# A change to a kernel

A Trainium2 kernel in Tile. Each change is traced through the code before it is run; then its result is given, and at the end why.

## The inputs

From the reference program:

~~~python
D_MODEL = 1024
BATCH = 1
SEQ = 2048
DEPTH = 1
GRID_W = 64
CTX_LEN = 256
N_MIXERS = 2
N_A_LAYERS = (DEPTH + N_MIXERS - 1) // N_MIXERS
N_B_LAYERS = DEPTH // N_MIXERS
EPS = 1e-6
HG_EXPAND = 128
HG_HEADS = D_MODEL // HG_EXPAND
HG_DK = HG_EXPAND
HG_DV = D_MODEL // HG_HEADS
HG_F = HG_HEADS * HG_DK
CHUNK = 64
D_RNN = D_MODEL
LRU_BLOCKS = 4
LRU_BW = D_RNN // LRU_BLOCKS
LRU_CONV_W = 4
LRU_C = 8.0
D_FF = 2816
FFN_CONV_W = 3
kernel_name = "hybrid_hgrn2_rglru_convffn_prefix_dit"
_drawn_inputs = setup_inputs
def setup_inputs(seed: int = 0) -> dict:
    key = jax.random.key(seed)
    ks = iter(jax.random.split(key, 32))
    nrm = lambda shape, s: jax.random.normal(next(ks), shape, jnp.float32) * s
    D = D_MODEL
    a0 = jax.random.uniform(next(ks), (N_B_LAYERS, 2, D_RNN), jnp.float32, 0.9, 0.999)
    sig = a0 ** (1.0 / LRU_C)
    lam = jnp.log(sig) - jnp.log1p(-sig)
    return {
        "x": nrm((BATCH, SEQ, D), 1.0),
        "c": nrm((BATCH, D), 1.0),
        "ctx": nrm((BATCH, CTX_LEN, D), 1.0),
        "c_ctx": nrm((D,), 1.0),
        "w_ada": nrm((DEPTH, D, 6 * D), D ** -0.5),
        "b_ada": nrm((DEPTH, 6 * D), 0.02),
        "norm_g": 1.0 + nrm((DEPTH, 2, D), 0.02),
        "hg_w_in": nrm((N_A_LAYERS, D, 5 * D), D ** -0.5),
        "hg_lb_logits": nrm((N_A_LAYERS + 1, 2, HG_F), 0.1),
        "hg_gnorm": 1.0 + nrm((N_A_LAYERS, HG_DV), 0.02),
        "hg_w_out": nrm((N_A_LAYERS, D, D), D ** -0.5),
        "lru_w_in": nrm((N_B_LAYERS, D, 2 * D_RNN), D ** -0.5),
        "lru_conv_w": nrm((N_B_LAYERS, LRU_CONV_W, D_RNN), LRU_CONV_W ** -0.5),
        "lru_conv_b": nrm((N_B_LAYERS, D_RNN), 0.02),
        "lru_wa": nrm((N_B_LAYERS, 2, LRU_BLOCKS, LRU_BW, LRU_BW), LRU_BW ** -0.5),
        "lru_ba": nrm((N_B_LAYERS, 2, D_RNN), 0.02),
        "lru_wx": nrm((N_B_LAYERS, 2, LRU_BLOCKS, LRU_BW, LRU_BW), LRU_BW ** -0.5),
        "lru_bx": nrm((N_B_LAYERS, 2, D_RNN), 0.02),
        "lru_lambda": lam,
        "lru_w_out": nrm((N_B_LAYERS, D_RNN, D), D_RNN ** -0.5),
        "ffn_w_up": nrm((DEPTH, D, 2 * D_FF), D ** -0.5),
        "ffn_conv_w": nrm((DEPTH, FFN_CONV_W, 2 * D_FF), FFN_CONV_W ** -0.5),
        "ffn_conv_b": nrm((DEPTH, 2 * D_FF), 0.02),
        "ffn_w_down": nrm((DEPTH, D_FF, D), D_FF ** -0.5),
        "final_g": 1.0 + nrm((D,), 0.02),
    }
def setup_inputs(seed=0):
    import zlib
    import numpy as np
    out = dict(_drawn_inputs(seed))
    spreads = {}
    factors = {'ctx': 8.0,
     'c_ctx': 6.804,
     'norm_g': 3.368,
     'hg_lb_logits': 8.0,
     'hg_gnorm': 4.748,
     'ffn_conv_b': 5.261,
     'final_g': 2.82}
    for name, (base, spread) in spreads.items():
        noise = np.random.default_rng([zlib.crc32(name.encode()), seed]).standard_normal(out[name].shape)
        drawn = base * np.exp(spread * noise) if base else spread * noise
        out[name] = __import__('jax').numpy.asarray(drawn.astype(out[name].dtype))
    for name, factor in factors.items():
        out[name] = (out[name] * factor).astype(out[name].dtype)
    return out
~~~

## The kernel

This version passes the check below. Parts that the changes do not touch are left out, as marked.

~~~python
import heapq
import numpy as np
from contextlib import ExitStack, contextmanager
import concourse.bass as bass
import concourse.tile as tile
import concourse.bacc as bacc
from concourse import mybir
from concourse.bass_utils import run_bass_kernel_spmd
F32 = mybir.dt.float32
F32R = mybir.dt.float32r
BF16 = mybir.dt.bfloat16
U32 = mybir.dt.uint32
AF = mybir.ActivationFunctionType
OP = mybir.AluOpType
AX = mybir.AxisListType
PSUM = bass.MemoryType.PSUM
DRAM = bass.MemoryType.DRAM
D = 1024
T = 2048
TC = 256
NH = 8
KT = 8
# ... lines 23 to 26 left out
HALF = T // 2
HT = NT // 2
# ... lines 29 to 32 left out
UT = 4
NS = 4 * UT
SEG = 33
def body(ctx, tc, a, out):
    nc = tc.nc
    pe, act, dve, pool, sp = nc.tensor, nc.scalar, nc.vector, nc.gpsimd, nc.sync
    cst = ctx.enter_context(tc.tile_pool(name="cst", bufs=1))
    dr = ctx.enter_context(tc.tile_pool(name="dr", bufs=1, space=DRAM))
# ... lines 41 to 51 left out
    def small(name, shape=(128, 8), dt=F32):
        return cst.tile(list(shape), dt, name=name)
# ... lines 54 to 59 left out
    def split(h, l, src):
        i = act.activation(h, src, AF.Copy)
        j = dve.tensor_tensor(l, src, h.bitcast(F32), OP.subtract)
        return i.ins, j.ins
    @contextmanager
    def behind_of(pair):
        with tc.issue_after(pair[0]), tc.issue_after(pair[1]):
            yield
# ... lines 68 to 73 left out
    def pool_(stack, name, bufs=1, **kw):
# ... lines 75 to 81 left out
        squared.append(act.activation(junk, xt, AF.Square, accum_out=ss).ins)
# ... lines 83 to 90 left out
    def normalize(xt, junk, stp, after=()):
# ... lines 92 to 136 left out
    cv_d = [dr.tile([128, 2, 2, 128], F32, name=f"cv{i}") for i in range(NH // 2)]
# ... lines 138 to 140 left out
    w_d = [[dr.tile([128, 2 * D], F32, name=f"w{h}{ty}") for ty in (1, 2)] for h in range(NH)]
# ... lines 142 to 149 left out
    def ticking():
        clock, agenda, asked = [0], [], []
        def at(when, f):
            heapq.heappush(agenda, (when, len(asked), f))
            asked.append(when)
# ... lines 155 to 157 left out
        def tick():
            clock[0] += 1
            run(clock[0])
        return clock, at, run, tick
    class Blocks:
        def __init__(self, ring, eng=pool):
            self.ring, self.w, self.eng = ring, {}, eng
# ... lines 165 to 168 left out
        def sums(self, eng, s1, s2):
# ... lines 170 to 172 left out
            self.src.update(S1=s1, S2=s2)
# ... lines 174 to 181 left out
        def split(self, n, w=None):
            if n in self.w:
                return
            if n == "S3" and n not in self.src:
                self.sum3(self.eng)
            if n == "S4" and n not in self.src:
                self.sum4("S2", self.eng)
            if w is None:
                w = self.ring()
            self.w[n] = w
            return split(w[:, 0], w[:, 1], self.src[n])
# ... lines 193 to 198 left out
    def early():
# ... lines 200 to 209 left out
        clock, at, run, tick = ticking()
        def ring():
# ... lines 212 to 218 left out
        def half_tile(tag, bufs, name=None):
            return pb.tile([128, UT, 128], F32, name=name or tag, tag=tag, bufs=bufs)
        def flat(x):
            return x.rearrange("p a b -> p (a b)")
# ... lines 223 to 232 left out
        def turn_tok(tp, ts, ks):
            for i, k in enumerate(ks):
                for j, t in enumerate(ts):
                    pe.transpose(tp[:, i, j], staged[t][:, k * 128:(k + 1) * 128], ident)
        silv = sil.rearrange("p (two k) -> p k two", two=2)
        silp = flat(half_tile("out", 4, "silp"))[:, 0:KT * 32].rearrange("p (k n) -> p k n", k=KT)
# ... lines 239 to 247 left out
        vb = [Blocks(ring) for _ in range(4)]
        def raw_v(p):
            raw = []
            for i in range(2):
# ... lines 252 to 255 left out
                sp.dma_start(r, a["w_in"][2 * p + i, 3])
# ... lines 257 to 286 left out
        with tc.issue_after(squared[-1]):
            made = vb[0].split("A11")
        m2 = flat(half_tile("out", 4, "m2"))
# ... lines 290 to 306 left out
        def split_ctx(g):
            b = cxt[:, g // 2, :, :, 2 * (g % 2):2 * (g % 2) + 2]
            return split(b[:, :, 0], b[:, :, 1], hmc[g].rearrange("p k s n -> p s k n"))
        made = evict_ctx(0)
        for f, g in ((evict_ctx, 1), (split_ctx, 0), (evict_ctx, 2), (split_ctx, 1),
                     (vb[0].split, "A12"), (evict_ctx, 3), (split_ctx, 2), (split_ctx, 3)):
# ... lines 313 to 326 left out
        def w_aside(p):
            for i, n in enumerate(("A21", "A22")):
                then(vb[p].split, n, aside[:, 2 * (p == 1) + i])
        def w_main(p):
            for n in ("A11", "A12"):
                if n not in vb[p].w:
                    then(vb[p].split, n, aside[:, 2 + (n == "A12")] if p == 3 else None)
# ... lines 334 to 337 left out
        def unit0(k):
# ... lines 339 to 343 left out
            return split(b[:, :, 0], b[:, :, 1], hm)
        hm1 = {}
        def unit1(k):
# ... lines 347 to 350 left out
            if k >= 4:
                b = block(1, 1)[:, :, :, k % 4]
                return split(b[:, :, 0], b[:, :, 1], hm)
            b = lp.tile([128, UT, 2, 128], F32R, name="stg", tag="stg", bufs=1)
            made = split(b[:, :, 0], b[:, :, 1], hm)
# ... lines 356 to 368 left out
        def put_split(n, j, src):
            split(rhs[n][:, :, 0, j], rhs[n][:, :, 1, j], src)
        def context_row(p, i, z):
            for kh, n in enumerate(("A21", "A22") if i else ("A11", "A12")):
                w = vb[p].w[n]
                for k in range(4):
                    h, l = [cxt[:, kh, :, x, k] for x in range(2)]
                    first, last = kh == k == 0, kh == 1 and k == 3
                    pe.matmul(z, w[:, 0, k], h, start=first, stop=False, skip_group_check=True)
# ... lines 378 to 380 left out
        def turned_out(o, dst, after=8):
# ... lines 382 to 387 left out
            at(clock[0] + after, turn)
# ... lines 389 to 395 left out
        for k in range(KT):
            at(clock[0] + 38 + 4 * k, lambda k=k: then(unit0, k))
        for p in range(4):
# ... lines 399 to 405 left out
            if p == 2:
                at(clock[0] + 4, lambda: norms(range(HT + UT, HT + UT + 2)))
                at(clock[0] + 14, lambda: norms(range(HT + UT + 2, NT)))
# ... lines 409 to 414 left out
        c0 = clock[0]
# ... lines 416 to 423 left out
        def finished(g, p, i, u, o, z=None):
            h, t0 = p.h + i, HT * g + UT * u
            if p.ty != 3:
                act.activation(o, o if z is None else z, AF.Silu)
                sp.dma_start(stashed(t0, UT, 3, h) if p.ty else q_d[h][t0 // UT], o)
            else:
                if z is not None:
                    act.activation(o, z, AF.Copy)
                turned_out(o, v_d[h][t0 // UT])
# ... lines 433 to 459 left out
        def raw_tiles(x):
            if not x:
                return [p.tile([128, 2, 4, 128], F32, name="raw", tag=tag, bufs=2 if p is rawp else 1)
# ... lines 463 to 466 left out
        def load_raws(pairs, x):
            tiles = raw_tiles(x) if isinstance(x, bool) else [raw_tiles(True)[i] for i in x]
            for p in pairs:
                p.raws([tiles.pop(0) for _ in range(2)])
                for i, r in enumerate(p.raw):
                    sp.dma_start(r.rearrange("p i k n -> p (i k n)"), a["w_in"][p.h + i, p.ty])
        class Heads(Blocks):
            def __init__(self, ty, h, eng):
                super().__init__(ring, eng)
                self.ty, self.h, self.z, self.summed = ty, h, {}, False
            def first_half(self, tile):
                sp.dma_start(tile, a["w_in"][self.h, self.ty])
                self.src = dict(zip(("A11", "A12"), (tile.rearrange("p (i k n) -> p i k n", i=2, k=4)[:, i]
                                                     for i in range(2))))
            def prepare(self, n):
# ... lines 482 to 486 left out
                self.split(LEFT[n])
        todo = []
        vs = [Heads(3, 2 * i, dve) for i in range(4)]
        for p, b in zip(vs, vb):
            p.w.update({n: b.w[n] for n in ("A11", "A12")})
# ... lines 492 to 495 left out
        for i in (0, 2):
            todo += [(1, p, n) for n in ("B11", "B21") for p in vs[i:i + 2]]
        todo += [(1, p, n) for n in ("B11", "B21") for p in gs[0:2]]
        todo.append((1, gs[2], "B11"))
        loads = {len(todo) - 5: (vs[0:2], False)}
        todo += [(1, p, n) for n in FACTORS[2:] for p in vs[0:2]]
        todo.insert(-9, (1, gs[2], "B21"))
        loads[len(todo) - 11] = [gs[2]], (0, 1)
        loads[len(todo) - 10] = [vs[2]], (2, 3)
        todo += [(1, gs[2], n) for n in FACTORS[2:]]
        loads[len(todo) - 4] = [vs[3]], (0, 1)
        todo += [(1, p, n) for n in FACTORS[2:] for p in vs[2:4]]
        loads[len(todo) - 6] = gs[0:2], False
        todo += [(1, p, n) for n in FACTORS[2:] for p in gs[0:2]]
        qs = [Heads(0, h, dve) for h in range(0, NH, 2)]
        loads[len(todo) - 9] = qs[0:2], True
        todo += [(1, p, n) for n in FACTORS for p in qs[0:2]]
        loads[len(todo) - 12] = qs[2:4], False
        todo += [(1, p, n) for n in FACTORS for p in qs[2:4]]
        turn_over = len(todo)
        for i, (ty, h) in enumerate(((3, 0), (3, 4), (4, 0), (4, 4), (0, 0), (0, 4))):
            both = [Heads(ty, h, pool), Heads(ty, h + 2, pool)]
            loads[len(todo) - 12] = both, i % 2 == 0
            todo += [(0, p, n) for n in FACTORS for p in both]
        last_use = {}
        for i, (g, p, n) in enumerate(todo):
# ... lines 522 to 538 left out
        def side_tokens(j, now):
# ... lines 540 to 549 left out
            def load():
                for u in range(2):
                    t = UT * u + j
                    sp.dma_start(xs[u], a["x"][t * 128:(t + 1) * 128])
# ... lines 554 to 570 left out
            load()
            at(now, norm)
            for i, (u, g) in enumerate(((0, 0), (0, 1), (1, 0), (1, 1))):
# ... lines 574 to 578 left out
        spare = []
        def spare_raw():
            if not spare:
                spare.extend([hq.tile([128, 4, D], F32, name="spare", tag="cxt", bufs=1), 0])
            spare[1] += 1
            return spare[0][:, (spare[1] - 1) % 4]
        def ada_rest():
            def load(n):
                i, k = divmod(n, KT)
                raw = spare_raw()
                sp.dma_start(raw, a["w_ada"][k * 128:(k + 1) * 128, (2 + i) * D:(3 + i) * D])
                return raw
            ahead = [load(n) for n in range(2)]
            yield
            for i in range(4):
                acc_ = lp.tile([128, D], F32, name="acc", tag="stg", bufs=1)
                for k in range(KT):
                    raw = ahead.pop(0)
                    s_ = sil[:, k:k + 1]
                    if k:
                        dve.scalar_tensor_tensor(acc_, raw, s_, acc_, OP.mult, OP.add)
                    else:
                        dve.tensor_scalar(acc_, raw, s_, None, OP.mult)
                    if k == KT - 1:
                        row = spare_raw()[:, 0:256]
                    if KT * i + k + 2 < 4 * KT:
                        ahead.append(load(KT * i + k + 2))
                    yield
                z = ps.tile([128, 256], F32, name="z", tag="tr")
                for n in range(4):
                    pe.matmul(z[32 * n:32 * n + 8], ones, acc_[:, n * 256:(n + 1) * 256],
                              start=True, stop=True, skip_group_check=True)
                for n in range(4):
# ... lines 612 to 618 stand in the diff
                factor_raw.extend([hq.tile([128, 2, UT, 4, 128], F32, name="fraw", tag="cxt", bufs=1), 0])
            raw = factor_raw[0][:, factor_raw[1] % 2]
            factor_raw[1] += 1
            i, kh = [(i, p.index(n)) for i, p in enumerate(PARTS) if n in p][0]
            sp.dma_start(raw, part_d[i][:, :, 4 * kh:4 * kh + 4])
            f = into()
            for j in range(UT):
                at(clock[0] + 9 + j, lambda j=j: split(f[:, j, 0], f[:, j, 1], raw[:, j]))
            return f
        def next_factor(n):
            rhs[n] = load_factor(n, lambda: factor_tile(n))
        LOOK = 4
        ready = 0
        for i, (g, p, n) in enumerate(todo):
            if i == 4:
                for kk in PLAIN:
                    if PLAIN[kk] != "B12":
                        rhs[PLAIN[kk]] = block(*kk)
# ... lines 637 to 644 stand in the diff
                g_, p_, n_ = todo[ready]
                p_.prepare(n_)
                ready += 1
            product(g, p, n)
            if last_use[g, n] == i:
                if g == 0 and n == "T2":
                    for _ in rest:
                        pass
                    factor_raw.clear()
                if g == 1:
                    next_factor(n)
                elif n == "T2":
                    tok.clear()
                    tok.update({kk: rhs[m] for kk, m in PLAIN.items() if m in rhs})
                    load_factor("B12", lambda: block(1, 0))
        run(1 << 30)
        ce.close()
        l0, l1 = vec[:, V_LB:V_LB + 16], vec[:, V_LB + 16:V_LB + 32]
# ... lines 663 to 672 left out
        dve.reciprocal(mx, mx)
# ... lines 674 to 687 left out
    def heads_core(kq, o_, t, oi_tile, small_tile, between=(), urgent=False):
        between = list(between)
# ... lines 690 to 697 left out
        for hs, oi in zip(q4s, ois):
# ... lines 699 to 709 left out
        for hs, oi in zip(q4s, ois):
# ... lines 711 to 718 left out
        scaled = dve.tensor_tensor(o, o, rs[:, 0:4, None].to_broadcast([128, 4, 128]), OP.mult).ins
        if urgent:
            with tc.issue_after(scaled):
# ... lines 722 to 725 left out
    def heads_turn(o_, g_, gh, gl, tp_tile):
        for hs in q4s:
# ... lines 728 to 731 left out
            last_split.append(split(gh[:, hs], gl[:, hs], tp))
    first_out = []
    early()
    clock, at, run, tick = ticking()
# ... lines 736 to 740 left out
    fix = pool_(c1, "fix")
    gp = pool_(c1, "gp", 2)
    xp = pool_(c1, "xp")
    def mixer_scan():
# ... lines 745 to 750 left out
                               compare_op=OP.is_ge, fill=0.0, base=blk - 1, channel_multiplier=-1)
        mf, mb = [fix.tile([128, 1, 128], F32, name=n) for n in ("mf", "mb")]
        for m, s in ((mf, 1), (mb, -1)):
            pool.memset(m, 1.0)
            q = m[:, 0].rearrange("p (a b) -> p a b", b=32)
            in_block(m[:, 0].rearrange("p (a c) -> p a c", a=2), 64)
            pool.affine_select(out=q, in_=q, pattern=[[32 * s, 4], [s, 32]],
                               compare_op=OP.is_ge, fill=0.0, base=0, channel_multiplier=-s)
        for i in range(2):
            pool.memset(mb[64 * i:64 * i + 64, 0, 64 - 64 * i:128 - 64 * i], 1.0)
        masks = [m.bitcast(U32).to_broadcast([128, UT, 128]) for m in (mb, mf)]
        scs = [ps.tile([128, UT, 128], F32, name=f"sc{d}", tag=f"sc{d}", bufs=1)
               for d in range(2)]
        for sc in scs:
            dve.memset(sc, 0.0)
        d1 = fix.tile([128, NS, SEG], BF16, name="d1")
        pool.memset(d1, 0.0)
        pool.memset(d1[:, :, 0:1], 1.0)
# ... lines 769 to 777 stand in the diff
            h, l = r[:, :, 0, k % 4], r[:, :, 1, k % 4]
            pe.matmul(z, w[:, 0, k], h, start=k == 0, stop=False, skip_group_check=True)
            pe.matmul(z, w[:, 0, k], l, start=False, stop=False, skip_group_check=True)
            pe.matmul(z, w[:, 1, k], h, start=False, stop=k == KT - 1, skip_group_check=True)
            if ticks:
                tick()
        def acc(z, w, rs):
            for k in range(KT):
                step(z, w, rs[k // 4], k, z.shape[1] == UT or k % 2)
        def project(w, u):
            n = 2 if u is None else UT
            z = ps.tile([128, n, 128], F32, name="z", tag="pj", bufs=3)
            acc(z, w, [cxt[:, kh] if u is None else tok[u, kh] for kh in range(2)])
            return z
        passed = []
        def gates(d, h, u, z):
            ns = 8 if u is None else NS
            F = Fs[2 if u is None else u][:, d, 0:ns, 1:SEG]
            zv = z.rearrange("p j (c t) -> p (j c) t", t=32)
            act.activation(F, zv[:, :, 31::-1] if d else zv, AF.Sigmoid)
            j = (1 - d) * NH + h
# ... lines 799 to 805 stand in the diff
        def factors(h, u, t0, q, v):
            nt = 2 if u is None else UT
            ns = 4 * nt
            F = Fs[2 if u is None else u]
            S = gp.tile([128, 2, ns, SEG], F32, name="S", tag="S", bufs=1)
            flat = lambda x: x.rearrange("p c t -> p (c t)")
            for d in range(2):
                dve.tensor_tensor_scan(flat(S[:, d]), flat(F[:, d]), flat(d1[:, 0:ns]), 0.0,
                                       OP.mult, OP.max)
            def mid(name, shape=(2, NS, 32), bufs=2, tag=None):
                return gp.tile([128, *shape], F32, name=name, tag=tag or name, bufs=bufs)
            ke = mid("ke", (2, ns, 32))
            dve.tensor_tensor(ke[:, 0], S[:, 0, :, 0:32], S[:, 0, :, 1:SEG], OP.subtract)
# ... lines 819 to 825 stand in the diff
            pool.tensor_tensor(pre[:, :, :, 2], pre[:, :, :, 1], tot[:, :, :, 1], OP.mult)
            pool.tensor_tensor(pre[:, :, :, 3], pre[:, :, :, 2], tot[:, :, :, 2], OP.mult)
            pool.tensor_tensor(sd, pre[:, :, :, 3], tot[:, :, :, 3], OP.mult)
            pool.tensor_copy(suf[:, :, :, 2], tot[:, :, :, 3])
            pool.tensor_tensor(suf[:, :, :, 1], suf[:, :, :, 2], tot[:, :, :, 2], OP.mult)
            pool.tensor_tensor(suf[:, :, :, 0], suf[:, :, :, 1], tot[:, :, :, 1], OP.mult)
            TBf = TB.rearrange("p r s g -> p r (s g)")
            def scaled(dst, src, w):
                w = w[..., None].to_broadcast(list(w.shape) + [32])
# ... lines 835 to 854 stand in the diff
                dve.tensor_tensor(qp[:, 0], qv, F[:, 0, :, 1:SEG], OP.mult)
                dve.tensor_tensor(qp[:, 1], qv, F[:, 1, :, 32:0:-1], OP.mult)
# ... lines 857 to 879 stand in the diff
            tr = ps.tile([128, n, 2, 128], F32, name="tr", tag="tr")
            for i in range(n):
                for d in range(2):
                    pe.transpose(tr[:, i, d], kd[:, d, 4 * (s0 + i):4 * (s0 + i) + 4], ident)
            kt = gp.tile([128, 2, 2, 128], F32, name="kt", tag="kt", bufs=2)
            act.activation(kt[:, 0:n], tr, AF.Copy)
            return kt
        def values(src):
            v = gp.tile([128, src.shape[1], 128], F32, name="v", tag=f"v{src.shape[1]}", bufs=2)
            sp.dma_start(v, src)
            return v
        def context_state(h, kd, sd, v):
            kts = []
            def state():
                kv = ps.tile([128, 2, 2, 128], F32, name="kv", tag="kv")
                for s in range(2):
                    for d in range(2):
                        pe.matmul(kv[:, d, s], kts[0][:, s, d], v[:, s], start=True, stop=True)
                kb = gp.tile([128, 2, 128], F32, name="kb", tag="sk", bufs=2)
                act.activation(kb, kv[:, 0], AF.Copy)
                dve.tensor_copy(Sf[:, h], kv[:, 1, 0])
                dve.scalar_tensor_tensor(Sf[:, h], Sf[:, h], sd[:, 1, 1:2], kv[:, 1, 1],
                                         OP.mult, OP.add)
                dve.scalar_tensor_tensor(Sb[:, h], kb[:, 1], sd[:, 0, 0:1], kb[:, 0],
                                         OP.mult, OP.add)
            return lambda: kts.append(turned(kd, 0, 2)), state
        def f_state(h, t0):
            if t0 >= HT and h >= NH - 2:
                return tops[0][:, 4 * (NH - 1) + h - NH + 2]
            return Sf[:, h]
        def unit_steps(h, t0, m):
            kts, states = [], []
            at_ = gp.tile([128, UT, 128], F32, name="at", tag="at", bufs=2)
            q_ = act if h == NH - 1 and t0 == NT - UT else sp
            def scores():
# ... lines 915 to 926 stand in the diff
                                else slice(j, j + 1)
                            score(d, s, ke[:, d, 4 * s + j], j,
                                  qp[:, d, 4 * s + qc.start:4 * s + qc.stop], qc)
                kts.append(turned(m["kd"], 2, 2))
                for d in range(2):
                    dve.copy_predicated(ABs[d], masks[d], scs[d])
                made_last.append(dve.tensor_tensor(at_, *ABs, OP.add).ins)
            def stepped(p):
                if p == 0:
                    states.append(gp.tile([128, UT - 1, 128], F32, name="states", tag="states",
                                          bufs=1))
                kt, sd, qi, v = kts[p], m["sd"], m["qi"], m["v"]
                late = is_late(h, t0 + 2 * p + 1)
                st = [f_state(h, t0)] + [states[0][:, i] for i in range(UT - 1)] + [f_state(h, t0)]
                kv = ps.tile([128, 2, 2, 128], F32, name="kv", tag="kv")
                for d in (1, 0):
                    for i in range(2):
                        pe.matmul(kv[:, d, i], kt[:, i, d], v[:, 2 * p + i], start=True, stop=True)
                for i in range(1 if late else 2):
                    s = 2 * p + i
                    dve.scalar_tensor_tensor(st[s + 1], st[s], sd[:, 1, s:s + 1], kv[:, 1, i],
                                             OP.mult, OP.add)
                sk = gp.tile([128, 2, 128], F32, name="sk", tag="sk", bufs=2)
# ... lines 950 to 953 left out
                q_.dma_start(stashed(t0 + s, n, 0, h), sk[:, 0:n])
                sp.dma_start(stashed(t0 + s, n, 1, h), qi[:, 0, 4 * s:4 * (s + n)].rearrange(
                    "p (j g) t -> p j (g t)", g=4))
            def outputs(p):
                st = [f_state(h, t0)] + [states[0][:, i] for i in range(UT - 1)]
                o = ps.tile([128, 2, 128], F32, name="o", tag="o")
                qi, v = m["qi"], m["v"]
                for i in range(2):
                    s = 2 * p + i
                    late = is_late(h, t0 + s)
                    pe.matmul(o[:, i], qi[:, 1, 4 * s:4 * s + 4], st[s], start=True, stop=False)
                    if late:
                        pe.matmul(o[:, i], qi[:, 0, 4 * s:4 * s + 4], Sb[:, h], start=False, stop=False)
# ... lines 967 to 970 left out
                so = gp.tile([128, 2, 128], F32, name="so", tag="so", bufs=2)
                act.activation(so[:, 0:n], o[:, 0:n], AF.Copy)
                q_.dma_start(stashed(t0 + 2 * p, n, 2, h), so[:, 0:n])
# ... lines 974 to 977 left out
        def keep_gate(h, t0, g):
            for i in range(UT):
                if is_late(h, t0 + i):
                    last_turn(g[:, i])
                else:
                    (act if h == NH - 1 and t0 >= HT else sp).dma_start(
                        stash[t0 + i][:, 3, h], g[:, i])
        made_last = []
        def tied(f):
            with tc.issue_after(made_last[-1]):
                return f()
        spare = []
        def spare_raw():
            if not spare:
                spare.extend([hq.tile([128, 4, D], F32, name="spare", tag="cxt", bufs=1), 0])
            spare[1] += 1
            return spare[0][:, (spare[1] - 1) % 4]
# ... lines 995 to 1009 left out
        def load_out_weight(k):
            if k < 4:
                p, tag = ((xp, "hm"), (xp, "xt"), (rawp, "raw"), (rawp, "raw"))[k]
                wraw[k] = p.tile([128, D], F32, name="wraw", tag=tag, bufs=1 if p is xp else 2)
# ... lines 1014 to 1017 left out
        def split_out_weight(k):
            split(w_out_part("h", k), w_out_part("l", k), wraw[k])
# ... lines 1020 to 1031 left out
        def top_outputs(hs):
            n, t = len(hs), NT - 1
            kv, qb, o, g = [top_part(i) for i in range(4)]
            ss, rs = [gp.tile([128, NH], F32, name=m, tag=m, bufs=2) for m in ("ss8", "rs8")]
            top_rs[hs] = rs
            oi = ps.tile([128, n, 128], F32, name="oi", tag="o")
            for j, h in enumerate(hs):
# ... lines 1039 to 1041 left out
            for j, h in enumerate(hs):
# ... lines 1043 to 1047 left out
        def top_scaled(hs):
            for j, h in enumerate(hs):
# ... lines 1050 to 1052 left out
        def top_turned(hs):
            r = slice(hs[0], hs[-1] + 1)
            tp = ps.tile([128, len(hs), 128], F32, name="tp", tag="tr")
            for j, h in enumerate(hs):
# ... lines 1057 to 1059 left out
            with tc.issue_after(passed[-1]):
                split(gls[0][:, r], gls[1][:, r], g)
        def last_out(o):
            h, t = NH - 1, NT - 1
            ss, rs = [gp.tile([128, NH], F32, name=m, tag=m, bufs=2) for m in ("ss8", "rs8")]
            y = gp.tile([128, 2, 128], F32, name="y15", tag="so", bufs=2)
            act.activation(y[:, 0], o, AF.Square, accum_out=ss[:, 0:1])
            rms_scale(rs[:, 0:1], ss[:, 0:1], 1, 128)
            act.activation(y[:, 1], o, AF.Copy, scale=rs[:, 0:1])
            dve.scalar_tensor_tensor(Sb[:, h], Sb[:, h], decb[:, h, t:t + 1], last_kv[0][:, 1],
                                     OP.mult, OP.add)
            def turn():
                tp = ps.tile([128, 128], F32, name="tp", tag="tr")
                pe.transpose(tp, y[:, 1], ident)
                last_o.append(tp)
            at(clock[0] + 5, turn)
        def last_turn(g):
            h, tp = NH - 1, last_o[0]
            dve.tensor_tensor(tp, tp, g, OP.mult)
            split(gls[0][:, h], gls[1][:, h], tp)
            first_out.append(tuple(gls))
        wts = {}
        def weight(g, h, ty):
# ... lines 1083 to 1096 stand in the diff
        order = [(g, h) for g in range(2) for h in range(NH)]
        def head(g, h):
            t0 = [HT * g, HT * g + UT]
            last = g == 1 and h == NH - 1
            def ctx_gates():
# ... lines 1102 to 1122 stand in the diff
            unit(0, (6, 11, 19, 21, 26, 30))
            n = order.index((g, h)) + 1
            ahead = [(*order[n], ty) for ty in (2, 1)] if n < len(order) else \
                [(g, hh, 4) for hh in (NH - 2, NH - 1)]
            for i, w in enumerate(ahead):
                at(clock[0] + 2 + 7 * i, lambda w=w: weight(*w))
            gate(1)
            unit(1, (6, 11, 19, 21, 24, 26) if last else (6, 11, 19, 21, 26, 30))
            if last:
                c = clock[0]
                for k in range(4):
                    at(c + 2 + k, lambda k=k: load_out_weight(k))
                for n, k in enumerate((4, 5, 6, 7)):
                    at(c + 8 + n, lambda k=k: load_out_weight(k))
                out_gate(NH - 2, 1)
                out_gate(NH - 2, 0)
                out_gate(NH - 1, 0)
                for k in range(4):
                    at(clock[0] + 1 + 2 * k, lambda k=k: split_out_weight(k))
                out_gate(NH - 1, 1)
        for g in range(2):
            for h in range(NH):
                c = clock[0]
# ... lines 1146 to 1154 left out
                if g == 1 and h == NH - 2:
                    at(c + 36, lambda: load_top(range(6)))
                    for i, hs in enumerate(((0, 1, 2, 3), (4, 5))):
# ... lines 1158 to 1184 left out
    RH = [128, HJ, 2, 4, 128]
    rhs_d = [{n: dr.tile(RH, F32, name=f"rhs{h}{n}") for n in RIGHT} for h in range(2)]
    NC = NFF // 2
# ... lines 1188 to 1208 left out
    def split_w(p, src, tag, bufs):
        w = p.tile([128, 2, 4, 128], F32R, name="w", tag=tag, bufs=bufs)
        split(w[:, 0], w[:, 1], src)
        return w
    fq = ctx.enter_context(ExitStack())
    qp = pool_(fq, "qp", side="right")
    PLACE_Q = {"T1": "ghl", "T2": "kq"}
    ghl2 = qp.tile([128, 2, 2, KT, 128], F32R, name="ghl", tag="ghl", bufs=1)
    ogs2 = qp.tile([128, 2, 2, NH, 128], F32, name="og", tag="og", bufs=1)
    kqs2 = qp.tile([128, 2, 2, NH, 128], F32, name="kq", tag="kq", bufs=1)
    raws = {}
    def raw_up(b):
        if not raws:
            raws["tile"] = qp.tile([128, 4, 2, 4, 128], F32, name="raw", tag="og", bufs=1)
# ... lines 1223 to 1227 left out
    def rhs_tile(n):
        if n in EARLY:
            return h2p.tile(RH, F32R, name=f"r{n}", tag=f"r{n}", bufs=1)
        if n in PLACE_Q:
            return qp.tile(RH, F32R, name=f"r{n}", tag=PLACE_Q[n], bufs=1)
# ... lines 1233 to 1244 left out
    class Pair(Blocks):
# ... lines 1246 to 1248 left out
        def load(self):
            self.raws([raw_up(b) for b in (self.c, NFF + self.c)])
    begun, behind = [], []
    first = [Pair(1, q) for q in range(2)]
    def mixer_out(c3):
# ... lines 1254 to 1296 left out
        def put(n, t, src):
            half, j = t // HT, t % HT // 2
            if half == 1 and n in EARLY:
                split(rhs[n][:, j, 0], rhs[n][:, j, 1], src)
# ... lines 1301 to 1309 left out
            put_split.append(split(w[:, 0], w[:, 1], src))
# ... lines 1311 to 1354 left out
        for t in range(NT - 1, -1, -1):
            lat = next_lat
            steps = ()
            if prev is not None:
# ... lines 1359 to 1377 left out
            if t == 1:
                load_rhs(1, "T2")
                for p in first:
                    p.load()
            if t == 0:
                for q, p in enumerate(first):
                    p.split("A11", hp.tile([128, 2, 4, 128], F32R, name="w", tag=("Sf", "Sb")[q],
# ... lines 1385 to 1392 left out
            if prev is not None and t:
# ... lines 1394 to 1402 left out
        last_put.append(hp.tile([128, 2, 4, 128], F32R, name="w", tag="Sb", bufs=1))
        for q, p in enumerate(first):
            p.split("A12", pl[0][:, q])
        for q, p in enumerate(first):
            p.sums(dve, *[pl[1][:, q, i].bitcast(F32) for i in range(2)])
        al = []
        for q, p in enumerate(first):
# ... lines 1410 to 1414 left out
        for q, p in enumerate(first):
            with tc.issue_after(kept) if q else ExitStack():
                p.split("S2", pl[0][:, 2 + q])
# ... lines 1418 to 1422 left out
        for q, p in enumerate(first):
            p.split("S1", None if q else p1)
        for q, p in enumerate(first):
# ... lines 1426 to 1430 left out
        for p in first:
            p.sum4("A12", dve)
        modulated2(0, *hms)
        with behind_of(put_split[-1]):
            for p in first:
# ... lines 1436 to 1438 left out
        for q, p in enumerate(first):
# ... lines 1440 to 1503 left out
    todo = []
    for half in (1, 0):
        for s in range(NFF // 2):
            pairs = [Pair(half, 2 * s + q) for q in range(2)]
            order = RIGHT
            if half == 1 and s == 0:
                pairs = first
                order = ("T1", "B22", "T3", "T4")
            todo += [(half, s, n, q, pairs) for n in order for q in range(2)]
# ... lines 1513 to 1520 left out
    def right_split(s, src):
        w = ring_tile([128, 2, 512])
        split(w[:, 0], w[:, 1], src)
        rights[s] = w[:, 0], w[:, 1]
    first_raw = []
    ring = {}
    def raw_down():
        if not ring:
            ring["tile"] = h2p.tile([128, 4, HALF], F32, name="rawd", tag="rB11", bufs=1)
            ring["n"] = 0
        ring["n"] += 1
        return ring["tile"][:, (ring["n"] - 1) % 4]
    def down_begin(i):
# ... lines 1534 to 1546 left out
        if 12 <= i:
            split(*lefts[i - 12], first_raw[i - 8])
# ... lines 1549 to 1552 left out
    for q, (u2, ug) in enumerate(begun):
        u2s[q], ugs[q] = u2, ug
    def prepare(g):
        if g >= len(todo):
            return
        half, s, n, q, pairs = todo[g]
        for p in pairs[:q + 1]:
            if id(p) not in loaded:
                loaded.add(id(p))
                p.load()
                p.sums(pool, *[wk.tile([128, 4, 128], F32, name=n, tag=n) for n in ("s1", "s2")])
        pairs[q].split(LEFT[n])
    loaded.update(id(p) for p in first)
    for n in ("T3", "T4"):
        load_rhs(1, n)
    with tc.high_priority(offset=tc.cur_priority - behind[0]), behind_of(behind[1]):
# ... lines 1569 to 1571 left out
    for g, (half, s, n, q, pairs) in enumerate(todo):
# ... lines 1573 to 1620 left out
        if g + 14 >= len(todo):
            down_begin(g + 14 - len(todo))
# ... lines 1623 to 1645 left out
    def load_left(s):
# ... lines 1647 to 1651 left out
        if ph == 1:
            return [a_block(1, 0, c, S[:, c].rearrange("p j n -> p (j n)")),
                    a_block(1, 1, c, left_raw())]
        if ph == 2:
            return [S[:, c].rearrange("p j n -> p (j n)"), a_block(0, 0, c, left_raw())]
# ... lines 1657 to 1659 left out
    def left_split(s, width, src, **kw):
# ... lines 1661 to 1666 left out
        made_left.append(split(h, l, src)[1])
    def make_left(s, raw):
# ... lines 1669 to 1673 left out
        if ph == 4:
            s4 = S[:, s % NC].rearrange("p j n -> p (j n)")
            dve.tensor_tensor(s4, raw[0], s4, OP.subtract)
    def load_right(s):
# ... lines 1678 to 1684 left out
        for i, blk in enumerate(blocks):
# ... lines 1686 to 1721 left out
    def finish(t, vs):
# ... lines 1723 to 1726 left out
        for i, v in enumerate(vs):
# ... lines 1728 to 1777 left out
    S = V = None
    for s in range(N):
        ph, c = divmod(s, NC)
        if s == 4:
# ... lines 1782 to 1785 left out
            S = wk.tile([128, NC, HT, 128], F32, name="S")
        if s == 4 * NC // 2:
            V = h2p.tile(ST, F32, name="V", tag="rB21", bufs=1)
# ... lines 1789 to 1830 left out
    def prepare_last(i):
        if i < len(pieces):
            j, cs = pieces[i]
            left_split(N + i, len(cs) * 128, S[:, cs.start:cs.stop, j], n=128)
    for i in range(2):
        prepare_last(i)
    for i, (j, cs) in enumerate(pieces):
# ... lines 1838 to 1841 left out
        for n, c in enumerate(cs):
# ... lines 1843 to 1848 left out
def layout(x, c, ctx, c_ctx, w_ada, b_ada, norm_g, hg_w_in, hg_lb_logits, hg_gnorm, hg_w_out,
# ... lines 1850 to 1855 left out
    w_in = f(hg_w_in)[0].reshape(KT, 128, 5, NH, 128).transpose(3, 2, 1, 0, 4).reshape(NH, 5, 128, D)
    w_up = f(ffn_w_up)[0].reshape(KT, 128, 2 * NFF, 128).transpose(2, 1, 0, 3).reshape(2 * NFF, 128, D)
    arrs = {"x": f(x)[0], "ctx": f(ctx)[0], "vecs": vecs, "conv": conv, "w_ada": f(w_ada)[0], "b_ada": f(b_ada),
            "w_in": w_in, "w_out": f(hg_w_out)[0], "w_up": w_up, "w_down": f(ffn_w_down)[0],
# ... lines 1860 to 1872 left out
~~~

## The check

Each version is built for the chip and then run in the instruction-level simulator with its race detector on. The run must end, and the outputs must be finite and agree with the reference within bounds. A version can fail by a data race, a semaphore race, a deadlock, NaN or inf, wrong values, a read of memory that it has not written, or a refusal by the build. The simulator fills memory that was never written with NaN and refuses most reads of bytes that still belong to an earlier tile. Tile gives a tile its slot at its first write; tiles of one tag take their slots in the order in which the code first writes them, while other ready work may be reordered; a deadlock over slots is found when the kernel is built.

## Change 1, to the kernel above

~~~diff
--- before.py
+++ after.py
@@ -612,7 +612,26 @@
                     act.activation(row[32 * n:32 * n + 8], z[32 * n:32 * n + 8], AF.Copy)
                 sp.dma_start(m_rows[i].rearrange("o (n c) -> (o n) c", n=4), row[0:128:32])
                 yield
-        rest = ada_rest()
+        def weights_rest():
+            todo = [(h, ty) for h in range(NH) for ty in (2, 1)]
+            ring = spare[0]
+            def load(n):
+                if n < len(todo):
+                    h, ty = todo[n]
+                    sp.dma_start(ring[:, n % 2], a["w_in"][h, ty])
+            load(0)
+            yield
+            hl = ring[:, 2:4]
+            for n, (h, ty) in enumerate(todo):
+                load(n + 1)
+                w = hl.bitcast(F32R)
+                split(w[:, 0], w[:, 1], ring[:, n % 2])
+                sp.dma_start(w_d[h][ty - 1], hl.rearrange("p i n -> p (i n)"))
+                yield
+        def all_rest():
+            yield from ada_rest()
+            yield from weights_rest()
+        rest = all_rest()
         factor_raw = []
         def load_factor(n, into):
             if not factor_raw:
@@ -637,8 +656,8 @@
             elif i == 0:
                 rhs["B11"], rhs["B21"] = block(0, 0), block(0, 1)
             if i == turn_over:
-                for m in range(37):
-                    at(clock[0] + 16 + 7 * m, lambda: next(rest, None))
+                for m in range(54):
+                    at(clock[0] + 16 + 5 * m + m // 4, lambda: next(rest, None))
             if i in loads:
                 load_raws(*loads[i])
             while ready < min(i + 1 + LOOK, len(todo)):
@@ -769,9 +788,12 @@
         Fs = [fix.tile([128, 2, n, SEG], F32, name=f"F{i}") for i, n in enumerate((NS, NS, 8))]
         ABs = [fix.tile([128, UT, 128], F32, name=f"AB{d}") for d in range(2)]
         TBs = [fix.tile([128, 4, n, 4], F32, name=f"TB{i}") for i, n in enumerate((UT, UT, 2))]
-        TXs = [fix.tile([128, 2, n, 4], F32, name=f"TX{i}") for i, n in enumerate((UT, UT, 2))]
-        for m in (*Fs, *TBs, *TXs):
+        TXs = [fix.tile([128, UT, 4], F32, name=f"TX{i}") for i in range(2)]
+        for m in (*Fs, *TBs):
             pool.memset(m, 1.0)
+        d2 = fix.tile([128, 2, NS, SEG], F32, name="d2")
+        pool.memset(d2, 0.0)
+        pool.memset(d2[:, :, :, 0:1], 1.0)
         for m in ABs:
             pool.memset(m, 0.0)
         def step(z, w, r, k, ticks=True):
@@ -799,7 +821,7 @@
             passed.append(act.activation(F, F, AF.Identity, bias=lb[:, j:j + 1],
                                          scale=oml[:, j:j + 1]).ins)
         def swish(z, tag):
-            x = gp.tile([128, UT, 128], F32, name=tag, tag=tag, bufs=2)
+            x = gp.tile([128, UT, 128], F32, name=tag, tag=tag, bufs=1)
             passed.append(act.activation(x, z, AF.Sigmoid).ins)
             dve.tensor_tensor(x, z, x, OP.mult)
             return x
@@ -819,7 +841,7 @@
             dve.tensor_tensor(ke[:, 1, :, 31::-1], S[:, 1, :, 0:32], S[:, 1, :, 1:SEG],
                               OP.subtract)
             tot = S[:, :, :, 32].rearrange("p d (s g) -> p d s g", g=4)
-            TB, TX = [x[2 if u is None else u] for x in (TBs, TXs)]
+            TB = TBs[2 if u is None else u]
             sd = mid("sd", (2, nt))
             pre, suf = TB[:, 0:4:2], TB[:, 1:4:2]
             pool.tensor_copy(pre[:, :, :, 1], tot[:, :, :, 0])
@@ -835,20 +857,23 @@
                 dve.tensor_tensor(dst, src, w, OP.mult)
             if u is None:
                 kd = mid("kd", (2, ns, 32), 1, "kdc")
-                scaled(kd, ke, TBf[:, 0:4:3])
-                return kd, sd
+                return kd, sd, lambda: scaled(kd, ke, TBf[:, 0:4:3])
+            TX = TXs[u]
             pool.tensor_copy(decb[:, h, t0:t0 + nt], sd[:, 0])
-            pool.tensor_copy(TX[:, 0, :, 0], tot[:, 0, :, 1])
-            pool.tensor_copy(TX[:, 0, :, 3], tot[:, 1, :, 2])
-            pool.tensor_copy(TX[:, 1, :, 0], tot[:, 1, :, 1])
-            pool.tensor_copy(TX[:, 1, :, 3], tot[:, 0, :, 2])
+            rt = mid("rt", (2, NS))
+            dve.reciprocal(rt, S[:, :, :, 32])
+            pool.tensor_copy(d2[:, 0, 2:NS:2, 0], rt[:, 0, 1:NS - 1:2])
+            pool.tensor_copy(d2[:, 1, 1:NS:2, 0], rt[:, 1, 0:NS:2])
+            pool.tensor_copy(TX[:, :, 1], tot[:, 1, :, 2])
+            pool.tensor_copy(TX[:, :, 2], tot[:, 0, :, 1])
+            pool.tensor_tensor(TX[:, :, 0], tot[:, 1, :, 1], tot[:, 1, :, 2], OP.mult)
+            pool.tensor_tensor(TX[:, :, 3], tot[:, 0, :, 1], tot[:, 0, :, 2], OP.mult)
             m = {"sd": sd, "ke": ke, "v": v}
             def suffix():
                 for d in range(2):
                     Fr = flat(F[:, d])[:, ::-1]
-                    dve.tensor_tensor_scan(Fr, Fr, flat(d1)[:, ::-1], 1.0, OP.mult, OP.max)
-                m["rt"] = mid("rt", (2, NS))
-                dve.reciprocal(m["rt"], S[:, :, :, 32])
+                    dve.tensor_tensor_scan(Fr, Fr, flat(d2[:, d])[:, ::-1],
+                                           1.0 if d else rt[:, 0, NS - 1:NS], OP.mult, OP.max)
             def rest():
                 m["qp"] = qp = mid("qp")
                 qv = q.rearrange("p j (c t) -> p (j c) t", t=32)
@@ -857,23 +882,24 @@
                 def seg(x):
                     return x.rearrange("p (s g) t -> p s g t", g=4)
                 m["qi"] = qi = mid("qi")
-                scaled(qi, qp, TBf[:, 1:3])
-                qm, km = [mid(n, (UT, 4, 32), bufs=1) for n in ("qm", "km")]
-                m.update(qm=qm, km=km)
-                scaled(qm[:, :, 0:2], seg(qp[:, 0])[:, :, 0:2], TX[:, 0, :, 0:2])
-                scaled(qm[:, :, 2:4], seg(qp[:, 1])[:, :, 2:4], TX[:, 0, :, 2:4])
-                scaled(km[:, :, 0:2], seg(ke[:, 1])[:, :, 0:2], TX[:, 1, :, 0:2])
-                scaled(km[:, :, 2:4], seg(ke[:, 0])[:, :, 2:4], TX[:, 1, :, 2:4])
-                def halves(x, first):
-                    c = x[:, 0, first]
+                c = TBf[:, 1, 0]
+                dve.tensor_tensor(qi.rearrange("p d (s g) t -> p d s (g t)", g=2),
+                                  qp.rearrange("p d (s g) t -> p d s (g t)", g=2),
+                                  bass.AP(tensor=c.tensor, offset=c.offset,
+                                          ap=[list(c.ap[0]), [NS + 1, 2], [2, NS // 2], [0, 64]]),
+                                  OP.mult)
+                m["km"] = km = mid("km", (UT, 4, 32), bufs=1)
+                scaled(km[:, :, 0:2], seg(ke[:, 1])[:, :, 0:2], TX[:, :, 0:2])
+                scaled(km[:, :, 2:4], seg(ke[:, 0])[:, :, 2:4], TX[:, :, 2:4])
+                def halves(x):
+                    c = x[:, 0, 0]
                     step, inner = (32, [1, 32]) if len(x.shape) > 3 else (1, [0, 32])
                     return bass.AP(tensor=c.tensor, offset=c.offset,
-                                   ap=[list(c.ap[0]), [(NS + 1 - 2 * first) * step, 2],
+                                   ap=[list(c.ap[0]), [(NS + 1) * step, 2],
                                        [2 * step, NS // 2], inner])
-                dve.tensor_tensor(halves(qp, 1), halves(qp, 1), halves(m["rt"], 1), OP.mult)
                 m["kd"] = kd = mid("kd", bufs=1)
                 scaled(kd, ke, TBf[:, 0:4:3])
-                made_last.append(dve.tensor_tensor(halves(ke, 0), halves(ke, 0), halves(m["rt"], 0),
+                made_last.append(dve.tensor_tensor(halves(ke), halves(ke), halves(rt),
                                                    OP.mult).ins)
             return m, suffix, rest
         def turned(kd, s0, n):
@@ -915,12 +941,13 @@
                 def score(d, s, k, kc, q, qc):
                     pe.matmul(scs[d][32 * kc:32 * kc + 32, s, 32 * qc.start:32 * qc.stop], k, q,
                               start=True, stop=True, skip_group_check=True)
-                ke, qp, qm, km = [m[n] for n in ("ke", "qp", "qm", "km")]
+                ke, qp, km = [m[n] for n in ("ke", "qp", "km")]
                 kts.append(turned(m["kd"], 0, 2))
                 for s in range(UT):
                     for j in range(4):
                         qc = slice(2 - j // 2 * 2, 4 - j // 2 * 2)
-                        score(0, s, km[:, s, j], j, qm[:, s, qc], qc)
+                        score(0, s, km[:, s, j], j,
+                              qp[:, 1 - j // 2, 4 * s + qc.start:4 * s + qc.stop], qc)
                     for d in range(2):
                         for j in range(4):
                             qc = slice(j // 2 * 2, j // 2 * 2 + 2) if j % 2 == 1 - d \
@@ -1083,14 +1110,12 @@
             if (g, h, ty) not in wts:
                 wts[g, h, ty] = w = wp.tile([128, 2, KT, 128], F32R, name="w", tag="w")
                 flat = w.bitcast(F32).rearrange("p i k n -> p (i k n)")
-                if g and ty < 3:
+                if ty < 3:
                     sp.dma_start(flat, w_d[h][ty - 1])
                 else:
                     raw = rawp.tile([128, D], F32, name="raw", tag="raw")
                     sp.dma_start(raw, a["w_in"][h, ty])
                     split(w[:, 0], w[:, 1], raw.rearrange("p (k n) -> p k n", k=KT))
-                    if ty < 3:
-                        sp.dma_start(w_d[h][ty - 1], flat)
             return wts[g, h, ty]
         cxt = hq.tile([128, 2, 2, 2, 4, 128], F32R, name="cxt", tag="cxt", bufs=1)
         sp.dma_start(cxt.bitcast(F32), cxt_d)
@@ -1102,21 +1127,21 @@
                 for d in range(2):
                     gates(d, h, None, project(weight(g, h, 2 - d), None))
                 cv = values(cv_d[h // 2][:, h % 2])
-                context = factors(h, None, None, None, None)
-                for dt, f in zip((8, 17), context_state(h, *context, cv)):
+                kd, sd, keys = factors(h, None, None, None, None)
+                for dt, f in zip((5, 9, 12), (keys, *context_state(h, kd, sd, cv))):
                     at(clock[0] + dt, f)
             def gate(u):
                 for d in range(2):
                     gates(d, h, u, project(weight(g, h, 2 - d), u))
             def unit(u, after):
                 n = t0[u] // UT
-                q = gp.tile([128, UT, 128], F32, name="q", tag="q", bufs=2)
+                q = gp.tile([128, UT, 128], F32, name="q", tag="q", bufs=1)
                 sp.dma_start(q, q_d[h][n])
                 m, *parts = factors(h, u, t0[u], q, values(v_d[h][n]))
                 for f, dt in zip((*parts, *unit_steps(h, t0[u], m)), after):
                     at(clock[0] + dt, f)
             def out_gate(hh, u):
-                keep_gate(hh, t0[u], swish(project(weight(g, hh, 4), u), "q"))
+                keep_gate(hh, t0[u], swish(project(weight(g, hh, 4), u), ("q", "kdc")[hh % 2 ^ u]))
             if g == 0:
                 ctx_gates()
             gate(0)
~~~

### Trace

1. Hunks in order.
   - `weights_rest` follows `ada_rest` on `spare[0]` (hq, tag "cxt"), writing DRAM `w_d[h][ty-1]`.
   - The number of `rest` ticks goes from 37 to 54, with new spacing.
   - `TXs` becomes two [128,UT,4] tiles with no memset. A new `d2` [128,2,NS,SEG] F32 is set to 0, with column 0 set to 1.
   - `swish` drops to bufs=1.
   - `factors`: the context keys are deferred, `rt` is taken early, column 0 of `d2` is filled from `rt`, TX is filled in four columns, and the suffix scan uses `d2`.
   - `rest`: `qi` uses one AP over `TBf`, `qm` goes, `km` uses the new TX, and `halves` loses an argument.
   - `score` reads `qp`.
   - `weight` always loads `w_d` for ty<3.
   - Head: the context ticks are 5, 9, 12; `q` has one buffer; `out_gate` alternates tags "q" and "kdc".

2. Does `weights_rest` finish before its slot is given on? `ada_rest` yields 1+4*(8+1)=37 times. `weights_rest` yields 1+16=17 times. The sum is 54, equal to `range(54)`. Its body runs only after `ada_rest` ends, so `spare[0]` exists. The first trip reads slot 0 and prefetches slot 1. Trip 8 reads slot 0 and prefetches slot 1. Trip 15 reads slot 1, and `load(16)` does nothing. Slots 2 and 3 hold h and l. Any trips still left are drained by `for _ in rest` before `factor_raw.clear()` and the next "cxt" tile. `load_factor` in g=1 allocates its tile before `turn_over`. Closed.

3. Is each `w_d` entry written before it is read, in the same layout? `(h, ty)` covers 8 heads times types 2 and 1, all emitted in `early()`. `hl.rearrange("p i n -> p (i n)")` is 2*1024 wide, and `weight` reads back "p (i k n)", also 2*8*128. The split is ACT Copy, then DVE subtract with `h.bitcast(F32)`, both in SBUF. The local names `todo`, `ring` and `load` shadow only inside the generator. Closed by the write in each trip.

4. Space: `d2` adds 2*16*33*4=4224 bytes. One "q" buffer gives back 4*128*4=2048, `qm` gives back 2048, and TX gives back 320-128=192. Net -64 bytes. The "kdc" tile was 2*8*32*4=2048 bytes and `swish` needs 2048. No growth.

5. Can the single "q" buffer lock? `rest` reads `q` 11 ticks after a unit, and each following `gate` runs two projects of 8 ticks, so the last reader is emitted before the next tile. In the last head, `out_gate(6,1)` takes "kdc", (6,0) "q", (7,0) "kdc", (7,1) "q". The first "q" swish comes after 16 ticks, more than 11. Closed.

6. The context order: `scaled(kd, ke, ...)` runs at tick 5 and the turn that reads `kd` at 9. The write comes first. The pool fills of TX touch columns 1, 2, 0 and 3, so no column of the memset-free tile is read unwritten. All these operands are in SBUF, legal for GpSimd. Closed.

7. The `qi` AP: the start is row 1, segment 0, with steps NS+1=17 and 2, eight counts, and 64 repeats. For d=0 it takes row 1, segments 0,2,..14. For d=1 the offset is 16+17=33, row 2 segment 1, and the last is 33+14=47, inside the 64 elements. In bounds.

8. The suffix scan: `Fr = flat(F[:, d])[:, ::-1]` is both input and output, so column 0 of each segment is rewritten. In the version before, data1 there was 1, F there was 1, and the product was at most 1, so column 0 stayed 1.0. Now take d=0, segment 14. The fill `d2[:, 0, 2:NS:2, 0]` puts `rt[0,13]`=1/total(13) there. The state at column 0 is max(F*state, 1/total(13)), so 1/total(13) seeds segment 13 as intended. But that same value is stored in `F[:, 0, 14, 0]`. The same happens at segments 2,4,..14 for d=0 and at 1,3,..15 for d=1, from `rt[1, 0:NS:2]`.

9. Who resets column 0 of F? `gates` writes `Fs[...][:, d, 0:ns, 1:SEG]`, and its Identity pass works on that same view. The `pool.memset(m, 1.0)` over `Fs` runs once, before the heads. `rest` only reads F, in columns 1:SEG and 32:0:-1. Nothing printed restores it.

10. Who reads it? In the next head with the same u, the forward scan runs over `flat(F[:, d])` with `d1`, mult then max. For (0,0) all of column 0 is 1.0 and S restarts at 1. For (0,1), d=0, segment 2, the state is max(rt_old(1)*S_new(1,32), 1), the ratio of the new head's total over segment 1 to the old head's. Where an old total is 1e-5 and the new one 3e-5, S restarts at 3 instead of 1. Gates differ by head and channel, so roughly half of the channels should exceed 1. Could `d1` hide it? Only where the ratio is at most 1, since max keeps the larger value.

11. Effect: every S value in such a segment is multiplied by the ratio, so `ke = S[0:32]-S[1:33]`, `tot`, `sd`, `pre`, `suf` and `rt` are scaled too. `sd` then carries the wrong decay into the states over the sequence and into `decb`. The context F (`Fs[2]`) never sees a suffix scan and stays right. The group normalisation works over a whole row, so it does not remove errors that differ per channel and segment.

12. Finite or not? The lower bound from `lb` keeps gates away from zero, and rt was already finite before the change. The ratio of two such totals is moderate, and the suffix at the next head takes max(rt_old*product, rt_new), mostly rt_new, so it does not compound without limit. Nothing shows inf as certain. The `lb` construction is partly left out, so this rests on the printed affine form.

13. Ordering of the fills: the `d2` and TX writes on GpSimd and the scans on DVE go through tiles that Tile tracks, so a write waits for the earlier scan. No unordered access appears.

14. Weighing: the weight staging, slots, space and access patterns close. The in-place suffix scan leaves reciprocals in column 0 of F, and the next head's forward scan multiplies by them. This happens on every schedule from the second head onward, for both units. The forecast is finite but wrong outputs, with overflow a lesser possibility.

Verdict before the run: it gives wrong values (chance of passing: 7 in 100).

### Result

The version produced NaN or inf.

~~~text
NonfiniteError: S_5406 has 11 nonfinite elements, 2.1484375%
~~~

## Trying a fix

Steps 8 to 10 found it. `S_5406` is an `S` tile; 11 elements at 2.1484375% mean 512 checked, the size of one `tot` column read over 128 partitions and UT segments. Column 0 of `F` must be 1.0 again before the next forward scan.

~~~diff
--- before.py
+++ after.py
@@ -875,4 +875,5 @@
                     dve.tensor_tensor_scan(Fr, Fr, flat(d2[:, d])[:, ::-1],
                                            1.0 if d else rt[:, 0, NS - 1:NS], OP.mult, OP.max)
+                pool.memset(F[:, :, :, 0:1], 1.0)
             def rest():
                 m["qp"] = qp = mid("qp")
~~~

After both suffix scans the memset returns every column 0 to 1.0, so the next forward scan restarts at 1 and the next suffix scan takes its seeds from `d2` alone. `rest` reads only columns 1 to 32, so it loses nothing. No space is added, and Tile orders the GpSimd write against the scans. Pairings in `qi`, `km` and `qp` agree algebraically with the version before. The remaining risk is underflow of `km` where totals are very small. Chance of passing: 85 in 100.

The patched version passed the check.

The run confirms that restoring column 0 of `F` is enough to pass; the patched version was not run on a chip. The patch cures the fault and keeps the whole change. It costs one GpSimd memset per unit, which waits for both suffix scans and precedes the next forward scan. The forecast's "from `d2` alone" is false: the first seeds are `rt[:, 0, NS - 1:NS]` and 1.0. Underflow of `km` at much smaller totals stays untested.

## Why change 1 failed

The deciding rule is arithmetic from the code: a carried scan restarts only where its multiplier is harmless. In the passing kernel the in-place suffix scan used `flat(d1)`, whose column 0 is 1, with start 1.0, so column 0 of `F` stayed 1, and `rt` was applied to `qp` afterwards. A chip running the failing scans would compute bad values as well.

The trace in hindsight. Steps 8 to 11 found the cause. Step 12 chose the wrong outcome: "The ratio of two such totals is moderate, and the suffix at the next head takes max(rt_old*product, rt_new), mostly rt_new, so it does not compound without limit."

No magnitude was computed. The 1e-5 and 3e-5 of step 10 rest on no computed gate. A total multiplies 32 gates, each a sigmoid scaled by `oml` and shifted by `lb` (how `lb` is made is partly left out, so its floor is not known here), and the printed inputs scale `norm_g` by 3.368, which likely widens the gate inputs. Gates averaging 0.1 would already give 1e-32 (an illustration, not run). A reciprocal of one head's total times a far larger total of another is then enormous.

The step also looked only at compounding from head to head. Within the second head's forward scan the state passes through up to seven poisoned columns in direction 0 and eight in direction 1, and max keeps whatever is above 1. "rt was already finite before the change" bounds each factor, not their product. The message does not show which product overflowed.

The byte sum in step 4, the 54 yields in step 2 and the indices in step 7 hold on recount, and the patched version passed with all three untouched.

To carry over. When an in-place scan over a tile kept across heads gets seeds other than 1, check who restores the separator columns before the next scan. Then bound the carried product over all segments with the real gate range before choosing between wrong values and overflow.
